# A change to a kernel

A Trainium2 kernel in raw Bass. Each change is traced through the code before it is run; then its result is given, and at the end why.

## The inputs

From the reference program:

~~~python
D_MODEL = 1024
BATCH = 1
SEQ = 256
DEPTH = 1
DEC_BATCH = 1
DEC_SEQ = 512
PAST_LEN = 128
DIFF_HEADS = 4
DIFF_HEAD_DIM = 64
DIFF_WIDTH = DIFF_HEADS * 2 * DIFF_HEAD_DIM
NA_HEADS = 8
NA_HEAD_DIM = 64
NA_WIDTH = NA_HEADS * NA_HEAD_DIM
GRID_W = 64
NA_WIN_ROWS = 8
NA_WIN_COLS = 16
NA_QCB = NA_WIN_COLS
NA_KCB = 2 * NA_WIN_COLS
NA_NCB = GRID_W // NA_QCB
GATE_WIDTH = 2 * D_MODEL
IN_SPLITS = [DIFF_WIDTH, 2 * DIFF_WIDTH, 3 * DIFF_WIDTH, 3 * DIFF_WIDTH + NA_WIDTH, 3 * DIFF_WIDTH + 2 * NA_WIDTH, 3 * DIFF_WIDTH + 3 * NA_WIDTH]
IN_WIDTH = 3 * DIFF_WIDTH + 3 * NA_WIDTH + GATE_WIDTH
T5_BUCKETS = 32
T5_MAX_DIST = 128
Q_BLOCK = 128
N_EXPERTS = 16
EXPERT_FF = 2816
CAPACITY_FACTOR = 2
EPS = 1e-6
kernel_name = "hybrid_diffattn_natten_ec_encoder"
_drawn_inputs = setup_inputs
def setup_inputs(seed: int = 0) -> dict:
    key = jax.random.key(seed)
    ks = jax.random.split(key, 24)
    f32 = jnp.float32
    def nrm(k, shape, scale):
        return scale * jax.random.normal(k, shape, f32)
    def gain(k, shape):
        return 1.0 + 0.02 * jax.random.normal(k, shape, f32)
    return {
        "x_prompt": nrm(ks[0], (BATCH, SEQ, D_MODEL), 1.0),
        "x_sample": nrm(ks[1], (DEC_BATCH, DEC_SEQ, D_MODEL), 1.0),
        "norm1_g": gain(ks[2], (DEPTH, D_MODEL)),
        "w_in": nrm(ks[3], (DEPTH, D_MODEL, IN_WIDTH), D_MODEL ** -0.5),
        "diff_q_norm": gain(ks[4], (DEPTH, DIFF_HEAD_DIM)),
        "diff_k_norm": gain(ks[5], (DEPTH, DIFF_HEAD_DIM)),
        "lambda_q1": nrm(ks[6], (DEPTH, DIFF_HEAD_DIM), 0.1),
        "lambda_k1": nrm(ks[7], (DEPTH, DIFF_HEAD_DIM), 0.1),
        "lambda_q2": nrm(ks[8], (DEPTH, DIFF_HEAD_DIM), 0.1),
        "lambda_k2": nrm(ks[9], (DEPTH, DIFF_HEAD_DIM), 0.1),
        "diff_subln_g": gain(ks[10], (DEPTH, 2 * DIFF_HEAD_DIM)),
        "rel_bias": nrm(ks[11], (T5_BUCKETS, DIFF_HEADS), 0.2),
        "na_q_norm": gain(ks[12], (DEPTH, NA_HEAD_DIM)),
        "na_k_norm": gain(ks[13], (DEPTH, NA_HEAD_DIM)),
        "na_rpb": nrm(ks[14], (DEPTH, NA_HEADS, 2 * NA_WIN_ROWS - 1, 2 * NA_WIN_COLS - 1), 0.2),
        "w_branch_diff": nrm(ks[15], (DEPTH, DIFF_WIDTH, D_MODEL), DIFF_WIDTH ** -0.5),
        "w_branch_na": nrm(ks[16], (DEPTH, NA_WIDTH, D_MODEL), NA_WIDTH ** -0.5),
        "w_out": nrm(ks[17], (DEPTH, D_MODEL, D_MODEL), D_MODEL ** -0.5),
        "norm2_g": gain(ks[18], (DEPTH, D_MODEL)),
        "w_router": nrm(ks[19], (DEPTH, D_MODEL, N_EXPERTS), D_MODEL ** -0.5),
        "w_expert_gate": nrm(ks[20], (DEPTH, N_EXPERTS, D_MODEL, EXPERT_FF), D_MODEL ** -0.5),
        "w_expert_up": nrm(ks[21], (DEPTH, N_EXPERTS, D_MODEL, EXPERT_FF), D_MODEL ** -0.5),
        "w_expert_down": nrm(ks[22], (DEPTH, N_EXPERTS, EXPERT_FF, D_MODEL), EXPERT_FF ** -0.5),
    }
def setup_inputs(seed=0):
    import zlib
    import numpy as np
    out = dict(_drawn_inputs(seed))
    spreads = {}
    factors = {'norm1_g': 2.838,
     'diff_q_norm': 4.521,
     'diff_k_norm': 3.909,
     'lambda_q1': 3.732,
     'lambda_k2': 8.0,
     'diff_subln_g': 4.205,
     'na_q_norm': 8.0,
     'na_k_norm': 8.0,
     'na_rpb': 2.69,
     'norm2_g': 3.677}
    for name, (base, spread) in spreads.items():
        noise = np.random.default_rng([zlib.crc32(name.encode()), seed]).standard_normal(out[name].shape)
        drawn = base * np.exp(spread * noise) if base else spread * noise
        out[name] = __import__('jax').numpy.asarray(drawn.astype(out[name].dtype))
    for name, factor in factors.items():
        out[name] = (out[name] * factor).astype(out[name].dtype)
    return out
~~~

## The kernel

This version passes the check below. Parts that the changes do not touch are left out, as marked.

~~~python
import math
from contextlib import ExitStack
import concourse.bass as bass
from concourse import mybir
P = 128
D = 1024
SP_, SS = 256, 512
N = SP_ + SS
NT = N // P
KD = D // P
HW = 512
FF = 2816
E = 16
HF = FF // 2
QF = FF // 4
# ... lines 16 to 20 left out
LAM0 = 0.8 - 0.6 * math.exp(0.0)
# ... lines 22 to 33 left out
AX = mybir.AxisListType
C_ID, C_TOK, C_SLOT, C_POW = 0, 128, 134, 198
C_W = C_POW + 64
R_G1, R_GAIN, R_G2, R_RT = 0, KD, KD + 8, 2 * KD + 8
R_W = R_RT + KD * E
UNIT = 4 * 512
CHUNKS = []
for _stage, _kinds in (("pd", ("q", "k", "v")), ("pn", ("q", "k", "v")),
                       ("g", ("gate_d0", "br_d0", "gate_d1", "br_d1", "gate_n0", "br_n0", "gate_n1", "br_n1")),
                       ("o", ("out0", "out1"))):
    for _kind in _kinds:
        _at = CHUNKS[-1][2] + CHUNKS[-1][3] if CHUNKS else 0
        CHUNKS.append((_stage, _kind, _at, 1 if _kind[:2] == "br" else 2))
# ... lines 47 to 52 stand in the diff
    XU += [("gate", _q, 0), ("gate", _q, 1)]
    if _q == 2:
        XU += [("down", 0, _c) for _c in range(4)]
# ... lines 56 to 62 left out
def after(kind, part, c=1):
# ... lines 64 to 72 left out
def encoder(nc, x_prompt, x_sample, x_turned, w_in, vectors, lambdas, bias_diff, bias_prompt, bias_sample, w_branch_diff, w_branch_na,
            w_out, norm2_g, w_expert_gate, w_expert_up, w_expert_down, consts, y_prompt, y_sample):
    ctx = ExitStack()
    with ctx:
# ... lines 77 to 79 left out
        def sem(name):
            return ctx.enter_context(nc.semaphore(name))
        cst = at("cst", 0, C_W)
        rows = at("rows", 264, R_W)
        small = at("small", 416, 320)
        wrt_v = rows[:, R_RT:R_RT + KD * E].rearrange("p (k e) -> p k e", k=KD)
# ... lines 86 to 93 left out
        hTh = at("hT_high", 7104, 6144, dt=F32R).rearrange("p (k n) -> p k n", k=KD)
        hTl = at("hT_low", 13248, 6144, dt=F32R).rearrange("p (k n) -> p k n", k=KD)
        wraw = at("w_raw", 19392, 2 * UNIT).rearrange("p (b k n) -> p b k n", b=2, k=4)
        wh = at("w_high", 23488, 2 * UNIT, dt=F32R).rearrange("p (b k n) -> p b k n", b=2, k=4)
        wl = at("w_low", 27584, 2 * UNIT, dt=F32R).rearrange("p (b k n) -> p b k n", b=2, k=4)
        qT = at("qT", 31680, 3072).rearrange("p (c n) -> p c n", c=4)
        kT = [at(f"kT{r}", off, 3072).rearrange("p (c n) -> p c n", c=4) for r, off in enumerate((34752, 49280))]
# ... lines 101 to 112 left out
        xT = at("xT", 31680, KD * N).rearrange("p (k n) -> p k n", k=KD)
        junk = at("junk", 37824, 1024)
        lamv = at("lamv", 49024, 256).rearrange("p (v d) -> p v d", v=4)
# ... lines 116 to 142 left out
        xTh = at("xT_high", 25536, KD * CAP, dt=F32R)
        xTl = at("xT_low", 26304, KD * CAP, dt=F32R)
# ... lines 145 to 151 left out
        ident = cst[:, C_ID:C_ID + 128]
        tokid = cst[:, C_TOK:C_TOK + NT]
        slot1 = cst[:, C_SLOT:C_SLOT + 64]
        mhalf = cst[:, C_POW:C_POW + 64]
# ... lines 156 to 164 left out
        lam = small[:, 160:164]
        gains = rows[:, R_GAIN:R_GAIN + 8]
        g1 = rows[:, R_G1:R_G1 + KD]
        g2 = rows[:, R_G2:R_G2 + KD]
# ... lines 169 to 173 left out
        zero = small[0:E, 169:170]
        aff = small[:, 200:296].rearrange("p (t e) -> p t e", t=NT)
        PS = ctx.enter_context(nc.psum_tensor("PS", [P, 8, 512], F32))
# ... lines 177 to 184 stand in the diff
        s_vst = [sem(f"values_stored{half}") for half in range(2)]
        s_vw = [sem(f"value_windows_loaded{i}") for i in range(2)]
        s_pha = sem("act_done_with_stage")
        s_phd = sem("dve_done_with_stage")
        s_dv = sem("dve_chain")
        s_lam = sem("lambda_sums_ready")
        s_lae = sem("lambda_exps_ready")
        w_loaded = [sem(f"unit_loaded{b}") for b in range(2)]
        w_high = sem("unit_high_ready")
        w_split = sem("unit_split_ready")
        w_prod = sem("unit_tile_products")
        x_loaded = [sem(f"x_unit_loaded{b}") for b in range(RAWS)]
        x_high = sem("x_unit_high_ready")
        x_split = sem("x_unit_split_ready")
        x_used = sem("x_unit_used")
        sems = {}
        def S(stage, name):
            k = f"{stage}_{name}"
            if k not in sems:
                sems[k] = sem(k)
            return sems[k]
# ... lines 206 to 221 left out
        def product_done(eng, chunk, t):
            eng.wait_ge(w_prod, NT * (chunk[2] + chunk[3] - 1) + t + 1)
        OUT = UNITS - 4
        def out_done(eng, t, c):
            eng.wait_ge(w_prod, NT * OUT + 2 * OUT_ORDER.index((t, c)) + 2)
        def out_bank(t, c):
            return OUT_ORDER.index((t, c)) % 2
        def second_unit(br):
            return [c[2] for c in CHUNKS if c[0] == {"diff": "pn", "na": "g"}[br]][0] + 1
        def split_slot(n):
            return (wh_o[:, n - OUT - 2], wl_o[:, n - OUT - 2]) if n >= OUT + 2 else (wh[:, n % 2], wl[:, n % 2])
# ... lines 233 to 236 left out
        def _(sp):
            def src_of(stage, kind, u):
                if kind[:2] == "br":
                    return {"d": w_branch_diff, "n": w_branch_na}[kind[3]][int(kind[4])]
                if stage == "o":
                    return w_out[int(kind[3]), u]
                if stage == "g":
                    return w_in[6 + {"d": 0, "n": 2}[kind[5]] + int(kind[6]), u]
# ... lines 245 to 254 stand in the diff
                for u in range(max(u0, 2), u0 + nu):
                    sp.wait_ge(w_split, u - 1)
                    load_unit(u, src_of(stage, kind, u - u0))
                if kind == "gate_d0":
                    grid = v_dram.rearrange("(r c) n -> r c n", c=GW)
                    for half in range(2):
                        for t in range(2 + 2 * half, 4 + 2 * half):
                            sp.wait_ge(S("pn", "pused"), 2 * NT + V_ORDER["pn"].index(t) + 1)
                            sp.dma_start(v_dram[(t - 2) * P:(t - 1) * P, :], vv[:, t, :]
                                         ).then_inc(s_vst[half], 16)
                    for half, j in ((0, 0), (0, 1), (1, 0), (1, 1), (0, 2), (0, 3), (1, 2), (1, 3)):
                        c0 = WINDOWS[j]
                        sp.wait_ge(s_vst[max(half, j // 2)], 32)
                        sp.dma_start(vw[j // 2][:, j % 2, half, :], grid[4 * half:4 * half + 4, c0:c0 + 32, :]
                                     ).then_inc(s_vw[j // 2], 16)
                if kind == "out0":
                    sp.wait_ge(S("g", "yn_t"), NT)
                    for t in range(NT):
                        sp.dma_start(xv[:, t, :], xsrc(x_prompt, x_sample, t)).then_inc(s_x[t], 16)
            stage_done(sp, 6)
            sp.wait_ge(S("o", "m_t"), 2 * NT)
            sp.wait_ge(w_high, UNITS)
            with sp.Fori(0, E) as e:
                for w, (kind, q, c) in enumerate(XU):
                    sp.wait_ge(x_split, e * NXU + w + 1)
                    b = w % RAWS
                    if kind == "down":
                        f0, nf = DT[c]
                        src = w_expert_down[e, q, :, f0 * D:(f0 + nf) * D]
                        dst = xraw[:, b, 0:nf * D]
                    else:
                        src = (w_expert_gate if kind == "gate" else w_expert_up)[e, q, c]
                        dst = xraw[:, b, 0:4 * QF]
                    sp.dma_start(dst, src).then_inc(x_loaded[b], 16)
        @block.gpsimd
        def _(pool):
# ... lines 291 to 293 left out
                pool.dma_start(bias[:, h % 2, :], bias_diff[h]).then_inc(s_b[h % 2], 16)
            def load_prompt(i):
                pool.dma_start(bias_p[i], bias_prompt[i]).then_inc(S("na", f"bias_prompt{i}"), 16)
# ... lines 297 to 305 stand in the diff
            rsqrt(nrs, nss, NT, S("n1", "ss"), 1, S("n1", "rs"))
            def norm_rs(stage, jobs, w):
                for j in range(jobs):
                    rsqrt(rs[:, j % 4, 0:w], ss[:, j % 4, 0:w], w, S(stage, "ss"), j + 1, S(stage, "rs"))
            norm_rs("pd", 12, 8)
# ... lines 311 to 318 left out
            norm_rs("pn", 12, 8)
# ... lines 320 to 329 left out
            def parts(r, r3, t0, nt):
# ... lines 331 to 336 left out
                for m in range(3):
# ... lines 338 to 340 left out
                    if m < 2:
                        i.then_inc(S("rt", "pool"), 1)
                        pool.wait_ge(S("rt", "pool"), chain[0] + 1)
                        g.tensor_tensor(r, r, part, ALU.subtract).then_inc(S("rt", "pool"), 1)
# ... lines 345 to 354 left out
            for w in range(2):
                n = unit_width(w)
                pool.wait_ge(x_high, w + 1)
                nc.gpsimd.tensor_tensor(xl[:, w, 0:n], xraw[:, w, 0:n], xh[:, w, 0:n].bitcast(F32), ALU.subtract
# ... lines 359 to 366 left out
            def scatter(e):
                pool.wait_ge(S("x", "ye"), e + 2)
                for y, rows, idx in ((y_sample, ye[0:CS, :], idxs), (y_prompt, ye[CS:CAP, :], idxp)):
                    pool.indirect_dma_start(y, bass.IndirectOffsetOnAxis(ap=idx[:, e + 1:e + 2], axis=0), rows, None,
                                            compute_op=ALU.add).then_inc(S("x", "scattered"), 16)
                pool.wait_ge(S("x", "scattered"), 32 * (e + 1))
                pool.sem_inc(S("x", "ye_free"), 1)
            pool.sem_inc(S("x", "ye_free"), 2)
# ... lines 375 to 388 left out
            scatter(E - 1)
            pool.wait_ge(S("x", "xe"), 16 * (E + 1))
        @block.tensor
# ... lines 392 to 398 stand in the diff
                return mm(out, sl, mh, start=False, stop=last)
            def transposes(stage, jt, src, done):
                if jt >= 2:
                    pe.wait_ge(S(stage, "tev"), jt - 1)
                for c in range(4):
                    i = nc.tensor.transpose(PS[:, 6 + jt % 2, c * P:(c + 1) * P], src[:, c * P:(c + 1) * P], ident)
# ... lines 405 to 407 left out
            def chunk_product(chunks, c, u, t, sh, sl, bank_free):
                stage, kind, u0, nu = chunks[c]
                n = u0 + u
                tile = V_ORDER[stage][t] if kind == "v" else t
                if t == 0:
                    pe.wait_ge(w_split, n + 1)
                if u == 0:
                    bank_free(c, t)
                for k in range(4):
                    i = split_product(PS[:, t, :], sh[:, 4 * u + k, tile * P:(tile + 1) * P],
                                      sl[:, 4 * u + k, tile * P:(tile + 1) * P], wh[:, n % 2, k], wl[:, n % 2, k],
                                      u == 0 and k == 0, u == nu - 1 and k == 3)
                i.then_inc(w_prod, 1)
            def after_attention(br, t):
                pe.wait_ge(S(br, "biased" if t < 4 else "aT"), len(ATT[br]))
            def project(stage, before):
                chunks = [c for c in CHUNKS if c[0] == stage]
                steps = chunk_steps(chunks)
                def bank_free(c, t):
                    if c > 0:
# ... lines 428 to 444 stand in the diff
                        transposes(stage, jt, qn[:, jt % 2, :], "tr")
                        jt += 1
            def attend(br, stage, following):
                pe.wait_ge(S(stage, "tev"), 2 * NT)
# ... lines 449 to 452 left out
                for step in range(len(L) + 5):
                    if step < len(L):
# ... lines 455 to 458 left out
                        for m in range(nm):
# ... lines 460 to 462 left out
                            keys = kT[r][half, c, t0 * P:(t0 + nt) * P]
                            if br == "na" and t0 == 2:
                                keys = kT[r][:, c, SP_:N].rearrange("p (r c) -> p r c", c=GW)[
# ... lines 466 to 494 left out
                            i = nc.tensor.transpose(PS[:, 4 + a % 2, c * P:(c + 1) * P],
                                                    maps[:, a % 4, 0, c * P:(c + 1) * P], ident)
                        i.then_inc(S(br, "tr"), 1)
# ... lines 498 to 506 stand in the diff
                if c > 0:
                    kind = chunks[c - 1][1]
                    pe.wait_ge(S("g", "sig" if kind[:4] == "gate" else "mul"), NT * ((c - 1) // 2) + t + 1)
                else:
                    after_attention("na", t)
            def transpose_merged(j):
                t, q = j % NT, j // NT
                if j == 0:
                    pe.wait_ge(S("g", "tev"), 2 * NT)
                    pe.wait_ge(S("g", "mul"), 3 * NT)
                elif j >= NT:
                    pe.wait_ge(S("g", "mul"), 3 * NT + t + 1)
                if j >= 2:
                    pe.wait_ge(S("o", "tev"), j - 1)
# ... lines 521 to 524 left out
            for n, (c, u, t) in enumerate(chunk_steps(chunks)):
# ... lines 526 to 533 left out
                if kind == "gate_n1" and u == 1:
                    transpose_merged(t)
                if kind[:2] == "br" and u == 0 and t == 0:
                    pe.wait_ge(S("g", "tev"), NT if kind[3] == "d" else 2 * NT)
                sh, sl = (yTh, yTl) if kind[:2] == "br" else (hTh, hTl)
                if n >= START_EARLY:
# ... lines 540 to 543 left out
            def out_product(t, c, u, ks=range(4)):
# ... lines 545 to 548 left out
                if t == 0:
                    pe.wait_ge(w_split, OUT + 2 * c + u + 1)
                if c == 0:
                    pe.wait_ge(S("o", "tev"), u * NT + t + 1)
# ... lines 553 to 557 left out
                if ks[-1] == 3:
                    i.then_inc(w_prod, 1)
# ... lines 560 to 562 left out
            def transpose_x(t, halves=(0, 1)):
                for q in halves:
                    pe.wait_ge(S("o", "added"), OUT_ORDER.index((t, q)) + 1)
                    if t > 0:
                        pe.wait_ge(S("n2", "tev"), 2 * (t - 1) + q + 1)
# ... lines 568 to 573 left out
            def router_logits(t, ks=range(KD)):
# ... lines 575 to 577 left out
                for k in ks:
                    if k % 4 == 0:
                        pe.wait_ge(*((S("n2", "tev"), 2 * t + k // 4 + 1) if (t, k) != (NT - 1, 4) else
# ... lines 581 to 584 left out
            def transpose_aff(t):
                pe.wait_ge(S("rt", "aff"), t + 1)
                pe.wait_ge(*((S("rt", "copied"), t - 1) if t >= 2 else (S("o", "tev"), 2 * NT)))
# ... lines 588 to 666 left out
            xT = [a.rearrange("p (k s) -> p k s", k=KD) for a in (xTh, xTl)]
            hT = [a.rearrange("p (f s) -> p f s", f=FT) for a in (hidh, hidl)]
            with pe.Fori(0, E) as e:
                for w, (kind, q, c) in enumerate(XU):
                    b = w % SPLITS
                    pe.wait_ge(x_split, e * NXU + w + 1 + RAWS)
                    if kind == "down":
# ... lines 674 to 677 left out
                        for f in range(nf):
                            g = f0 + f
                            for half in range(2):
                                cols = slice(half * 512, (half + 1) * 512)
                                i = split_product(PS[0:CAP, 4 + half, :], hT[0][:, g, :], hT[1][:, g, :],
                                                  uh[:, f, cols], ul[:, f, cols], q == 0 and g == 0,
                                                  q == 1 and g == FT - 1)
                    else:
# ... lines 686 to 689 left out
                        for k in range(4):
                            for half in range(2):
                                cols = slice(half * QC, (half + 1) * QC)
                                i = split_product(PS[0:CAP, b0 + half, 0:QC], xT[0][:, 4 * c + k, :],
                                                  xT[1][:, 4 * c + k, :], uh[:, k, cols], ul[:, k, cols],
# ... lines 695 to 713 left out
        def _(act):
            a_ = nc.scalar.activation
            unit = [0]
# ... lines 717 to 738 stand in the diff
                    act.wait_ge(S("n1", "sq"), t)
                a_(junk, xv[:, t, :], ACT.Square, accum_out=nss[:, t:t + 1]).then_inc(S("n1", "sq"), 1)
# ... lines 741 to 748 stand in the diff
                a_(sq[:, j % 2, :], src, ACT.Square, scale=scale).then_inc(S(stage, "sq"), 1)
            def evac_t(stage, jt, g0):
                c, t = divmod(jt, NT)
                act.wait_ge(S(stage, "tr"), jt + 1)
                src = PS[:, 6 + jt % 2, :].rearrange("p (c n) -> p c n", c=4)
                gain = gains[:, g0 + c:g0 + c + 1]
                if c == 0 and stage == "pn" and t >= 2:
                    for row in range(2):
                        r = 2 * (t - 2) + row
                        into = qT[:, :, SP_:N].rearrange("p c (j r q) -> p c r j q", j=4, r=8)[:, :, r]
                        i = a_(into, src.rearrange("p c (r j q) -> p c r j q", r=2, j=4)[:, :, row], ACT.Copy,
                               scale=gain)
                elif c == 0:
                    i = a_(qT[:, :, t * P:(t + 1) * P], src, ACT.Copy, scale=gain)
                else:
                    for r in range(2):
                        rows = slice(64 * r, 64 * r + 64)
                        i = a_(kT[r][rows, :, t * P:(t + 1) * P], src[rows], ACT.Copy, scale=gain[rows])
                i.then_inc(S(stage, "tev"), 1)
            def project(stage, g0):
                chunks = [c for c in CHUNKS if c[0] == stage]
                jt = 0
                for c, (_, kind, u0, nu) in enumerate(chunks):
                    split_units(u0 + nu + 1)
                    for t in range(NT):
                        j = NT * c + t
# ... lines 775 to 786 stand in the diff
                            square("yd", t, y_tok["diff"][:, t, :])
                    if kind != "v":
                        split_units(u0 + nu + 2)
                act.wait_ge(S(stage, "tev"), 2 * NT)
                act.sem_inc(s_pha, 1)
            def attend(br):
# ... lines 793 to 795 left out
                for step in range(len(L) + 5):
                    a = step
                    if step == len(L) + 1:
                        split_units(second_unit(br) + 1)
                    if a < len(L):
                        n = L[a][3] * P
                        act.wait_ge(S(br, "biased"), a + 1)
                        for m in range(nm):
                            v = maps[:, a % 4, m, 0:n]
                            i = a_(v, v, ACT.Exp, bias=mx[:, a % 4, m:m + 1], scale=-1.0,
# ... lines 806 to 808 left out
                    if 0 <= a < len(L):
# ... lines 810 to 813 left out
                        a_(turned[:, a % 2, 0:n], PS[:, 4 + a % 2, 0:n], ACT.Copy).then_inc(S(br, "aT"), 1)
                    a = step - 5
                    if br == "diff" and a >= 0:
                        h, qt, t0, nt = L[a]
                        act.wait_ge(S(br, "pv"), a + 1)
                        a_(y_tok[br][:, t0 + qt, h * P:(h + 1) * P], PS[:, 6 + a % 2, 0:P], ACT.Copy,
                           scale=ri[:, a % 8, 0:1]).then_inc(S(br, "out"), 1)
                act.wait_ge(S(br, "aT"), len(L))
                act.sem_inc(s_pha, 1)
            act.wait_ge(S("n1", "rs"), 1)
# ... lines 824 to 828 left out
            def high_t(stage, jt, dst, signal, val, gain=None):
                act.wait_ge(signal, val)
                src = PS[:, 6 + jt % 2, :].rearrange("p (c n) -> p c n", c=4)
                if len(dst.shape) == 4:
                    src = PS[:, 6 + jt % 2, :].rearrange("p (c r q) -> p c r q", c=4, r=8)
# ... lines 834 to 839 left out
            for c, (_, kind, u0, nu) in enumerate(chunks):
                split_units(u0 + nu + 1)
                if kind[:4] == "gate":
                    half = int(kind[6])
                    for t in range(NT):
# ... lines 845 to 847 left out
                        elif kind == "gate_n0":
                            dst = yTh[:, :, cols] if t < 2 else window_order(yTh[:, :, SP_:N])[:, :, t - 2]
# ... lines 850 to 855 left out
                        dst = mm_[:, t, half * 512:(half + 1) * 512] if kind[5] == "d" else sg_n[:, t, :]
                        a_(dst, PS[:, t, :], ACT.Sigmoid, scale=nrs[:, t:t + 1]).then_inc(S("g", "sig"), 1)
# ... lines 858 to 862 left out
            act.sem_inc(s_pha, 1)
# ... lines 864 to 866 left out
            act.wait_ge(w_split, UNITS)
            def square_x(t):
# ... lines 869 to 871 left out
                a_(tn[:, t % 2, :], xv[:, t, :], ACT.Square, accum_out=nss2[:, t:t + 1]).then_inc(S("n2", "sq"), 1)
            def turned_x(t, halves=(0, 1)):
                for q in halves:
# ... lines 875 to 877 left out
                    a_(tT[:, t % 2, 4 * q:4 * q + 4, :], PS[:, 2 + q, :].rearrange("p (k n) -> p k n", k=4), ACT.Copy
                       ).then_inc(S("n2", "tev"), 1)
# ... lines 880 to 901 left out
            def unit_high(e, w):
# ... lines 903 to 905 left out
                a_(xh[:, w % SPLITS, 0:n], xraw[:, w % RAWS, 0:n], ACT.Copy).then_inc(x_high, 1)
# ... lines 907 to 912 left out
            def misc_high(what, j, n, bank):
                act.wait_ge(S("x", "misc"), n)
                c0, w = (j * 4 * CAP, 4 * CAP) if what == "tokens" else (HR[j % 3][0] * CAP, HR[j % 3][1] * CAP)
                dst = xTh if what == "tokens" else hidh
                a_(dst[:, c0:c0 + w], PS[:, bank, 0:w], ACT.Copy).then_inc(S("x", "misc_high"), 1)
            for q in range(PRE):
                misc_high("tokens", q, q + 1, 6 + q)
            def expert_body(e, last):
                for u in range(NXU):
                    if u == 0:
                        act.wait_ge(x_used, e * NXU + SPLITS)
                        act.wait_ge(S("x", "ye_free"), e + 1)
                        a_(ye.rearrange("p (h d) -> p h d", h=2), PS[0:CAP, 4:6, :], ACT.Copy,
                           scale=gate_s[:, bass.ds(e, 1)]).then_inc(S("x", "ye"), 1)
                    kind, q, c = XU[u]
                    if kind == "gate" and c == 1:
# ... lines 929 to 931 left out
                        a_(sg.rearrange("p (h f) -> p h f", h=2), PS[0:CAP, 0:2, 0:QC], ACT.Silu
# ... lines 933 to 939 left out
                    elif not last:
# ... lines 941 to 946 left out
            a_(ye.rearrange("p (h d) -> p h d", h=2), PS[0:CAP, 4:6, :], ACT.Copy,
               scale=gate_s[:, E:E + 1]).then_inc(S("x", "ye"), 1)
        @block.vector
        def _(dve):
            v = nc.vector
            def link(ins):
                chain_count[0] += 1
                ins.then_inc(s_dv, 1)
                dve.wait_ge(s_dv, chain_count[0])
            unit = [0]
            def low(out, src, high):
                return v.tensor_tensor(out, src, high.bitcast(F32), ALU.subtract)
# ... lines 959 to 997 stand in the diff
                    dve.wait_ge(S(stage, "qn"), j - 3)
                link(v.tensor_reduce(ss[:, j % 4, 0:heads], sq[:, j % 2, :].rearrange("p (h d) -> p h d", h=heads),
                                     AX.X, ALU.add))
                mean_eps(ss[:, j % 4, 0:heads], ss[:, j % 4, 0:heads], hd, S(stage, "ss"))
            def scale_q(stage, j, dst, src, heads, hd):
                dve.wait_ge(S(stage, "rs"), j + 1)
                r = rs[:, j % 4, 0:heads].unsqueeze(2).to_broadcast((P, heads, hd))
                return v.tensor_tensor(dst.rearrange("p (h d) -> p h d", h=heads),
                                       src.rearrange("p (h d) -> p h d", h=heads), r, ALU.mult
                                       ).then_inc(S(stage, "qn"), 1)
            def scale_proj(stage, j):
# ... lines 1009 to 1012 left out
                v.scalar_tensor_tensor(qn[:, j % 2, :].rearrange("p (h d) -> p h d", h=8),
                                       PS[:, j % NT, :].rearrange("p (h d) -> p h d", h=8), nrs[:, j % NT:j % NT + 1],
                                       r, ALU.mult, ALU.mult).then_inc(S(stage, "qn"), 1)
                dve.wait_ge(S(stage, "qn"), j + 1)
                dve.sem_inc(S(stage, "pused"), 1)
# ... lines 1018 to 1021 left out
                    scale_q("yd", t - 1, y, y, 4, 128)
                if t == NT - 1:
                    y = y_tok["diff"][:, t, :]
                    scale_q("yd", t, y, y, 4, 128)
# ... lines 1026 to 1034 stand in the diff
                                scale_proj(stage, j - 1)
                        else:
                            tile = V_ORDER[stage][t]
                            product_done(dve, chunks[c], t)
                            v.tensor_scalar(vv[:, tile, :], PS[:, t, :], nrs[:, tile:tile + 1], None, ALU.mult
                                            ).then_inc(S(stage, "pused"), 1)
                            if stage == "pn":
# ... lines 1042 to 1047 stand in the diff
            def attend(br):
                L = ATT[br]
                nm = 2 if br == "diff" else 1
                maps = sT if br == "diff" else s_na
                for step in range(len(L) + 5):
                    a = step
                    if step == len(L) + 1:
                        split_units(second_unit(br) + 1)
                    if a < len(L):
# ... lines 1057 to 1061 left out
                        elif qt == 0 and br == "na":
# ... lines 1063 to 1067 left out
                        for m in range(nm):
                            i = v.tensor_tensor_reduce(
                                out=maps[:, a % 4, m, 0:n], in0=PS[:, nm * (a % (4 // nm)) + m, 0:n],
                                in1=table,
                                scale=-1.0, scalar=3.0e38, op0=ALU.add, op1=ALU.min,
# ... lines 1073 to 1079 left out
                    if br == "diff" and 0 <= a < len(L):
                        n = L[a][3] * P
                        dve.wait_ge(S(br, "exp"), a + 1)
                        link(v.reciprocal(ri[:, a % 8, :], sm[:, a % 4, :]))
# ... lines 1084 to 1089 left out
                    if br == "na" and 0 <= a < len(L):
                        h, qt, t0, nt = L[a]
                        dve.wait_ge(S(br, "pv"), a + 1)
                        v.tensor_scalar(y_tok[br][:, t0 + qt, h * 64:(h + 1) * 64], PS[:, 6 + a % 2, 0:64],
                                        ri[:, a % 8, 0:1], None, ALU.mult).then_inc(S(br, "out"), 1)
                dve.wait_ge(S(br, "out"), len(L))
                dve.sem_inc(s_phd, 1)
            dve.wait_ge(S("n1", "rs"), 1)
# ... lines 1098 to 1101 left out
            def low_t(stage, jt, dl, dh, gain=None):
                dve.wait_ge(S(stage, "high"), jt + 1)
                src = PS[:, 6 + jt % 2, :].rearrange("p (c n) -> p c n", c=4)
                if len(dl.shape) == 4:
                    src = PS[:, 6 + jt % 2, :].rearrange("p (c r q) -> p c r q", c=4, r=8)
# ... lines 1107 to 1111 left out
                i.then_inc(S(stage, "tev"), 1)
            def merged_low(j):
                t, q = j % NT, j // NT
                dst = (slice(None), slice(4 * q, 4 * q + 4), slice(t * P, (t + 1) * P))
                low_t("o", j, hTl[dst], hTh[dst])
            chunks = [c for c in CHUNKS if c[0] == "g"]
            for c, (_, kind, u0, nu) in enumerate(chunks):
# ... lines 1119 to 1129 left out
                if kind[:2] == "br":
                    half = int(kind[4])
                    for t in range(NT):
# ... lines 1133 to 1135 left out
                        if kind[3] == "d":
                            v.tensor_tensor(m, m, PS[:, t, :], ALU.mult).then_inc(S("g", "mul"), 1)
                        else:
                            g = sg_n[:, t, :]
                            link(v.tensor_tensor(g, g, PS[:, t, :], ALU.mult))
                            v.tensor_tensor(m, m, g, ALU.add).then_inc(S("g", "mul"), 1)
# ... lines 1142 to 1145 left out
            dve.sem_inc(s_phd, 1)
# ... lines 1147 to 1149 left out
            v.tensor_tensor(wrt_v, wrt_v, g2.unsqueeze(2).to_broadcast((P, KD, E)), ALU.mult).then_inc(S("rt", "weights"), 1)
# ... lines 1151 to 1153 left out
            def add_x(t, c):
# ... lines 1155 to 1158 left out
                v.tensor_tensor(xs, xs, PS[:, out_bank(t, c), :], ALU.add).then_inc(S("o", "added"), 1)
# ... lines 1160 to 1166 left out
            def softmax(t):
# ... lines 1168 to 1170 left out
                v.tensor_tensor(rmx[:, r], rmx[:, r], nrs2[:, r], ALU.mult).then_inc(S("rt", "shift"), 1)
                dve.wait_ge(S("rt", "exp"), t + 1)
                link(v.reciprocal(rrs[:, r], rsm[:, r]))
                v.tensor_scalar(aff[:, t, :], aff[:, t, :], rrs[:, r], None, ALU.mult).then_inc(S("rt", "aff"), 1)
# ... lines 1175 to 1180 left out
            def ranks(out, sel, cum, w):
                link(v.tensor_tensor(sel, out, zero.to_broadcast((E, w)), ALU.is_lt))
                link(v.tensor_tensor_scan(cum, one.to_broadcast((E, w)), sel, 0.0, ALU.mult, ALU.add))
                v.tensor_tensor(cum, cum, sel, ALU.mult).then_inc(S("rt", "rank"), 1)
# ... lines 1185 to 1245 left out
            for r in range(CS // 8):
                top_round(r == 0, SP_, N, work)
                if r == 0:
                    dve.sem_inc(x_split, 1)
# ... lines 1250 to 1264 left out
            def unit_low(e, w):
                n = unit_width(w)
                dve.wait_ge(x_high, e * NXU + w + 1)
                low(xl[:, w % SPLITS, 0:n], xraw[:, w % RAWS, 0:n], xh[:, w % SPLITS, 0:n]).then_inc(x_split, 1)
            def misc_low(what, j, n, n_high, bank):
# ... lines 1270 to 1272 left out
                low(dl[:, c0:c0 + w], PS[:, bank, 0:w], dh[:, c0:c0 + w]).then_inc(S("x", "misc_read"), 1)
# ... lines 1274 to 1346 left out
def kernel(**inputs):
# ... lines 1348 to 1362 left out
    vectors = np.zeros((P, R_W), np.float32)
    vectors[:, R_G1:R_G1 + KD] = one["norm1_g"].reshape(KD, P).T
    for i, name in enumerate(("diff_q_norm", "diff_k_norm", "diff_subln_g", "na_q_norm", "na_k_norm")):
        vectors[:, R_GAIN + i] = np.tile(one[name], P // one[name].shape[0])
# ... lines 1367 to 1386 left out
~~~

## The check

Each version is built for the chip and then run in the instruction-level simulator with its race detector on. The run must end, and the outputs must be finite and agree with the reference within bounds. A version can fail by a data race, a semaphore race, a deadlock, NaN or inf, wrong values, a read of memory that it has not written, or a refusal by the build. The simulator fills memory that was never written with NaN and refuses most reads of bytes that still belong to an earlier tile. The race detector takes semaphore waits and drains, with what follows from them, as order. Queue order serves between TensorE's matmuls and transposes, except in the row-tile case below; on another engine it does not order a compute instruction's write after an earlier compute instruction's read, whatever the distance. It also counts as data races, when nothing orders them, two engines on one PSUM bank and 32-partition quadrant, reads included; two matmuls from different row tiles of one tiling mode into one bank and quadrant; and two Pool instructions in which different Q7 cores both read or both write the same 16 partitions, the cores being counted from each operand's start partition. A wait on an engine's compute instruction covers its earlier compute instructions. Most reads of SBUF or PSUM bytes last written under another tensor's name are refused, padding included.

## Change 1, to the kernel above

~~~diff
--- before.py
+++ after.py
@@ -47,6 +47,7 @@
 UNITS = CHUNKS[-1][2] + CHUNKS[-1][3]
 OUT_ORDER = [(0, 0), (1, 0), (0, 1), (1, 1)] + [(_t, _c) for _t in range(2, NT) for _c in range(2)]
 START_EARLY = 5
+LAG = {"pd": 3, "pn": 2}
 V_ORDER = {"pd": [0, 1, 2, 3, 4, 5], "pn": [2, 3, 4, 5, 0, 1]}
 XU = []
 for _q in range(4):
@@ -177,8 +178,9 @@
         t_dram = nc.dram_tensor("t_dram", [N, D], F32, kind="Internal").ap()
         v_dram = nc.dram_tensor("v_dram", [SS, HW], F32, kind="Internal").ap()
         s_x = [sem(f"x_loaded{t}") for t in range(NT)]
-        s_xT = [sem(f"xT_loaded{i}") for i in range(4)]
+        s_xT = {i: sem(f"xT_loaded{i}") for i in range(2, 4)}
         s_cst = sem("constants_loaded")
+        s_rows = sem("vectors_loaded")
         s_lamv = sem("lambdas_loaded")
         s_kz = sem("keys_zeroed")
         s_b = [sem(f"bias_loaded{b}") for b in range(2)]
@@ -245,10 +247,14 @@
                 return w_in[{"pd": 0, "pn": 3}[stage] + "qkv".index(kind), u]
             def load_unit(n, src):
                 sp.dma_start(wraw[:, n % 2], src.rearrange("p (k c) -> p k c", k=4)).then_inc(w_loaded[n % 2], 16)
-            for u in range(2):
-                for i in (2 * u, 2 * u + 1):
-                    sp.dma_start(xT[:, 2 * i:2 * i + 2, :], x_turned[:, 2 * i:2 * i + 2, :]).then_inc(s_xT[i], 16)
-                load_unit(u, src_of("pd", "q", u))
+            sp.dma_start(rows, vectors).then_inc(s_rows, 16)
+            first = src_of("pd", "q", 0).rearrange("p (k c) -> p k c", k=4)
+            for k in range(4):
+                sp.dma_start(xT[:, k, :], x_turned[:, k, :]).then_inc(S("n1", f"xT_loaded{k}"), 16)
+                sp.dma_start(wraw[:, 0, k], first[:, k]).then_inc(S("n1", f"w_loaded{k}"), 16)
+            for i in range(2, 4):
+                sp.dma_start(xT[:, 2 * i:2 * i + 2, :], x_turned[:, 2 * i:2 * i + 2, :]).then_inc(s_xT[i], 16)
+            load_unit(1, src_of("pd", "q", 1))
             for t in range(NT):
                 sp.dma_start(xv[:, t, :], xsrc(x_prompt, x_sample, t)).then_inc(s_x[t], 16)
             for stage, kind, u0, nu in CHUNKS:
@@ -297,9 +303,13 @@
             def load_sample(h):
                 pool.wait_ge(S("na", "biased"), 4 * (h % 2) + 4 if h < 2 else 16 + 4 * (h - 1))
                 pool.dma_start(bias_w[:, h % 2, :], bias_sample[h]).then_inc(S("na", f"bias_sample{h % 2}"), 16)
+            pool.wait_ge(S("n1", "tev"), 4)
+            pool.dma_start(cst, consts).then_inc(s_cst, 16)
+            pool.dma_start(lamv, lambdas).then_inc(s_lamv, 16)
+            pool.wait_ge(S("n1", "tev"), KD)
             load_diff(0)
             load_diff(1)
-            pool.wait_ge(s_cst, 32)
+            pool.wait_ge(s_cst, 16)
             def rsqrt(out, in_, w, wait, val, done):
                 pool.wait_ge(wait, val)
                 nc.gpsimd.tensor_tensor(out, in_, mhalf[:, 0:w], ALU.pow).then_inc(done, 1)
@@ -392,7 +402,6 @@
         def _(pe):
             mm = nc.tensor.matmul
             pe.sem_inc(x_used, SPLITS)
-            pe.wait_ge(s_cst, 32)
             def split_product(out, sh, sl, mh, ml, first, last):
                 mm(out, sh, mh, start=first, stop=False)
                 mm(out, sh, ml, start=False, stop=False)
@@ -428,17 +437,25 @@
                         pe.wait_ge(S(stage, "pused"), NT * (c - 1) + t + 1)
                     elif before is not None:
                         after_attention(before, t)
-                    elif t == 0:
-                        pe.wait_ge(S("n1", "tev"), 4)
+                if before is None:
+                    for k in range(4):
+                        pe.wait_ge(S("n1", "tev"), k + 1)
+                        pe.wait_ge(S("n1", "w_low"), k + 1)
+                        for t in range(NT):
+                            i = split_product(PS[:, t, :], hTh[:, k, t * P:(t + 1) * P], hTl[:, k, t * P:(t + 1) * P],
+                                              wh[:, 0, k], wl[:, 0, k], k == 0, False)
+                            if k == 3:
+                                i.then_inc(w_prod, 1)
+                    pe.wait_ge(s_cst, 16)
                 done_at, jt = [], 0
                 for n, (c, u, t) in enumerate(steps):
                     if before is None and (c, u, t) == (0, 1, 0):
                         pe.wait_ge(S("n1", "tev"), KD)
-                    if before is None or n >= START_EARLY:
+                    if n >= (NT if before is None else START_EARLY):
                         chunk_product(chunks, c, u, t, hTh, hTl, bank_free)
                     if u == 1 and c < 2:
                         done_at.append(n)
-                    while jt < len(done_at) and n >= done_at[jt] + 2:
+                    while jt < len(done_at) and n >= done_at[jt] + LAG[stage]:
                         if jt == 0 and before is not None:
                             pe.wait_ge(S(before, "out"), len(ATT[before]))
                         pe.wait_ge(S(stage, "qn"), jt + 1)
@@ -498,9 +515,9 @@
                     if step >= len(L):
                         chunk_product(chunks, 0, 0, step - len(L), hTh, hTl, lambda c, t: after_attention(br, t))
             project("pd", None)
-            pe.wait_ge(s_kz, 2)
             attend("diff", "pd", "pn")
             project("pn", "diff")
+            pe.wait_ge(s_kz, 2)
             attend("na", "pn", "g")
             chunks = [c for c in CHUNKS if c[0] == "g"]
             def g_bank_free(c, t):
@@ -717,22 +734,22 @@
             def split_units(upto):
                 while unit[0] < min(upto, UNITS):
                     n = unit[0]
-                    act.wait_ge(w_loaded[n % 2], 16 * (n // 2 + 1))
+                    act.wait_ge(w_loaded[n % 2], 16 * ((n + 1) // 2))
                     if n >= OUT + 2:
                         act.wait_ge(s_phd, 6)
                     elif n >= 2:
                         act.wait_ge(w_prod, NT * (n - 1))
                     a_(split_slot(n)[0], wraw[:, n % 2], ACT.Copy).then_inc(w_high, 1)
                     unit[0] += 1
-            for dst, src in ((rows, vectors), (cst, consts)):
-                act.dma_start(dst, src).then_inc(s_cst, 16)
-            act.dma_start(lamv, lambdas).then_inc(s_lamv, 16)
-            act.wait_ge(s_cst, 32)
+            act.wait_ge(s_rows, 16)
             for k in range(KD):
-                act.wait_ge(s_xT[k // 2], 16)
+                act.wait_ge(*((S("n1", f"xT_loaded{k}"), 16) if k < 4 else (s_xT[k // 2], 16)))
                 a_(hTh[:, k, :], xT[:, k, :], ACT.Copy, scale=g1[:, k:k + 1]).then_inc(S("n1", "high"), 1)
-                if k % 4 == 3:
-                    split_units(k // 4 + 1)
+                if k < 4:
+                    act.wait_ge(S("n1", f"w_loaded{k}"), 16)
+                    a_(wh[:, 0, k], wraw[:, 0, k], ACT.Copy).then_inc(S("n1", "w_high"), 1)
+            unit[0] = 1
+            split_units(2)
             for t in range(NT):
                 act.wait_ge(s_x[t], 16)
                 if t > 0:
@@ -741,8 +758,6 @@
             act.wait_ge(S("n1", "sq"), NT)
             act.wait_ge(S("n1", "high"), KD)
             act.sem_inc(s_pha, 1)
-            act.wait_ge(s_lam, 1)
-            a_(lam[:, 2:4], lam[:, 0:2], ACT.Exp).then_inc(s_lae, 1)
             def square(stage, j, src, scale=1.0):
                 if j >= 2:
                     act.wait_ge(S(stage, "ss"), j - 1)
@@ -775,12 +790,15 @@
                         if c < 2:
                             product_done(act, chunks[c], t)
                             square(stage, j, PS[:, t, :], nrs[:, t:t + 1])
-                        if jt <= j - 2 and jt < 2 * NT:
+                        if jt <= j - LAG[stage] and jt < 2 * NT:
                             evac_t(stage, jt, g0)
                             jt += 1
                     while c == 1 and jt < 2 * NT:
                         evac_t(stage, jt, g0)
                         jt += 1
+                    if stage == "pd" and c == 1:
+                        act.wait_ge(s_lam, 1)
+                        a_(lam[:, 2:4], lam[:, 0:2], ACT.Exp).then_inc(s_lae, 1)
                     if kind == "v" and stage == "pn":
                         act.wait_ge(S("pn", "ss"), 2 * NT)
                         for t in range(NT):
@@ -959,39 +977,44 @@
             def split_units(upto):
                 while unit[0] < min(upto, UNITS):
                     n = unit[0]
-                    dve.wait_ge(w_high, n + 1)
+                    dve.wait_ge(w_high, n)
                     high, lows = split_slot(n)
                     low(lows, wraw[:, n % 2], high).then_inc(w_split, 1)
                     unit[0] += 1
             dve.sem_inc(x_split, RAWS - 1)
-            dve.wait_ge(s_cst, 32)
+            dve.wait_ge(s_rows, 16)
             def mean_eps(out, in_, w, done):
                 return v.tensor_scalar(out, in_, 1.0 / w, EPS, ALU.mult, ALU.add).then_inc(done, 1)
             for k in range(KD):
                 dve.wait_ge(S("n1", "high"), k + 1)
                 v.scalar_tensor_tensor(hTl[:, k, :], xT[:, k, :], g1[:, k:k + 1], hTh[:, k, :].bitcast(F32), ALU.mult,
                                        ALU.subtract).then_inc(S("n1", "tev"), 1)
-                if k % 4 == 3:
-                    split_units(k // 4 + 1)
+                if k < 4:
+                    dve.wait_ge(S("n1", "w_high"), k + 1)
+                    low(wl[:, 0, k], wraw[:, 0, k], wh[:, 0, k]).then_inc(S("n1", "w_low"), 1)
+            dve.wait_ge(S("n1", "w_low"), 4)
+            dve.sem_inc(w_split, 1)
+            unit[0] = 1
+            split_units(2)
             dve.wait_ge(S("n1", "sq"), NT)
             mean_eps(nss, nss, D, S("n1", "ss"))
             dve.wait_ge(S("n1", "tev"), KD)
             dve.sem_inc(s_phd, 1)
-            for r in range(2):
-                v.memset(kT[r][64 * (1 - r):64 * (2 - r)], 0.0).then_inc(s_kz, 1)
-            dve.wait_ge(s_lamv, 16)
-            for m in range(2):
-                i = v.tensor_tensor(lamv[:, 2 * m, :], lamv[:, 2 * m, :], lamv[:, 2 * m + 1, :], ALU.mult)
-            link(i)
-            for m in range(2):
-                i = v.tensor_reduce(lam[:, m:m + 1], lamv[:, 2 * m, :], AX.X, ALU.add)
-            i.then_inc(s_lam, 1)
-            dve.wait_ge(s_lam, 1)
+            dve.wait_ge(s_cst, 16)
             for c, s_ in ((0, 0.125), (2, 1.0 - LAM0), (3, 0.125)):
                 i = v.tensor_scalar(gains[:, c:c + 1], gains[:, c:c + 1], s_, None, ALU.mult)
-            dve.wait_ge(s_lae, 1)
-            link(v.scalar_tensor_tensor(lam[:, 0:1], lam[:, 3:4], LAM0, lam[:, 2:3], ALU.subtract,
-                                        ALU.subtract))
+            def lambda_sums():
+                dve.wait_ge(s_lamv, 16)
+                for m in range(2):
+                    i = v.tensor_tensor(lamv[:, 2 * m, :], lamv[:, 2 * m, :], lamv[:, 2 * m + 1, :], ALU.mult)
+                link(i)
+                for m in range(2):
+                    i = v.tensor_reduce(lam[:, m:m + 1], lamv[:, 2 * m, :], AX.X, ALU.add)
+                i.then_inc(s_lam, 1)
+            def lambda_factor():
+                dve.wait_ge(s_lae, 1)
+                link(v.scalar_tensor_tensor(lam[:, 0:1], lam[:, 3:4], LAM0, lam[:, 2:3], ALU.subtract,
+                                            ALU.subtract))
             def reduce_sq(stage, j, heads, hd):
                 dve.wait_ge(S(stage, "sq"), j + 1)
                 if j >= 4:
@@ -1026,9 +1049,12 @@
             def project(stage):
                 chunks = [c for c in CHUNKS if c[0] == stage]
                 for c, (_, kind, u0, nu) in enumerate(chunks):
-                    split_units(u0 + nu + 1)
+                    if (stage, c) != ("pd", 0):
+                        split_units(u0 + nu + 1)
                     for t in range(NT):
                         j = NT * c + t
+                        if (stage, c, t) == ("pd", 0, 3):
+                            split_units(u0 + nu + 1)
                         if c < 2:
                             reduce_sq(stage, j, 8, 64)
                             if t > 0:
@@ -1042,6 +1068,10 @@
                                 norm_y(t)
                     if c < 2:
                         scale_proj(stage, NT * c + NT - 1)
+                        if stage == "pd":
+                            (lambda_sums, lambda_factor)[c]()
+                        else:
+                            v.memset(kT[c][64 * (1 - c):64 * (2 - c)], 0.0).then_inc(s_kz, 1)
                         split_units(u0 + nu + 2)
                 dve.wait_ge(S(stage, "pused"), 3 * NT)
                 dve.sem_inc(s_phd, 1)
~~~

### Trace

1. Hunks in order.
- Constants: `LAG = {"pd": 3, "pn": 2}`.
- Semaphores: `s_xT` keeps indices 2 and 3, and `s_rows` is new.
- SP: loads `rows`, then xT slices 0–3 alternating with four quarters of `wraw[:, 0]` on new semaphores, then xT pairs 2 and 3, then unit 1.
- Pool: loads `cst` and `lamv` after `tev` 4, and the bias after `tev` KD.
- PE: moves its `s_cst` wait behind unit 0's products, multiplies unit 0 quarter by quarter into banks 0–5, uses `LAG[stage]` for transposes, and moves `s_kz` to before `attend("na")`.
- ACT: new `w_loaded` count, unit 0 split by quarters on `n1_w_high`, evacuation lag `LAG[stage]`, and the lambda exp moved after pd chunk 1.
- DVE: waits on `w_high` at `n`, unit 0 lows on `n1_w_low`, `sem_inc(w_split, 1)`, lambda work in functions, kT memsets moved into stage pn, and one `split_units` call moved to t == 3.

2. `w_loaded`. Unit 0 no longer increments `w_loaded[0]`. The wait is `16 * ((n + 1) // 2)`: n=1 gives 16 on slot 1 (first load), n=2 gives 16 on slot 0 (first load there), n=3 gives 32 on slot 1, and n=4 gives 32 on slot 0. These match the loads issued.

3. Reuse of unit 0's buffers. Is `wraw[:, 0]` reloaded early? SP waits `w_split` 1 for u=2. DVE raises it after `dve.wait_ge(S("n1", "w_low"), 4)`, and each low waited for its ACT high, so both readers are done. For `wh[:, 0]`, ACT at n=2 waits `w_prod` 6, which the k == 3 products supply (six increments). That is the old total for unit 0.

4. Startup reads. ACT waits `s_rows` 16 before using g1, as does DVE. ACT waits per slice for xT and per quarter for the weights. The first transpose needs `ident` from `cst`, and PE waits `s_cst` 16 after unit 0's products. Pool issues `cst` at `tev` 4, which does not depend on PE. No cycle forms there.

5. Gains and lambdas. DVE scales the gains before any `qn`. PE's transposes wait on `qn` and ACT's evacuations wait on `tr`, so ACT sees scaled gains. `lambda_sums` waits `s_lamv`; ACT's exp waits `s_lam`; `lambda_factor` waits `s_lae`. DVE reaches the sums after chunk 0 and the factor after chunk 1, which matches ACT's place after its chunk 1 evacuations.

6. kT zeros. `v.memset(kT[c][64 * (1 - c):64 * (2 - c)], 0.0)` in stage pn gives `s_kz` its two increments before `attend("na")`. Diff attention reads `kT[r][half, c, ...]`. The lines defining `half` are left out, so whether diff touches the unwritten rows cannot be settled here. ACT's evacuation writes the other 64 partitions of each kT, so the memsets do not overlap it.

7. Does the longer lag fit the two-bank transpose ring in pd? PE's step numbers, taken unit by unit as the `w_prod` formula implies: chunk 0 u=0 is n 0–5, u=1 is n 6–11; chunk 1 u=0 is n 12–17, u=1 is n 18–23. `done_at` for chunk 0 is 6, 7, 8, 9, 10, 11. With `n >= done_at[jt] + LAG[stage]`, transposes jt=0..5 come at n=9..14.

Each one first runs `if jt >= 2: pe.wait_ge(S(stage, "tev"), jt - 1)`. So jt=4 at n=13 needs `tev` 3, and jt=5 at n=14 needs `tev` 4, meaning evacuations 0–3.

ACT runs one evacuation per j when `jt <= j - LAG[stage]`, after `product_done` and `square`. So evacuation 0 is at j=3, 1 at j=4, 2 at j=5, and evacuation 3 at j=6.

8. Can ACT reach the evacuation at j=6? There c=1, t=0, and `product_done` waits `NT * (chunk[2] + chunk[3] - 1) + t + 1` = 6 * (2 + 2 - 1) + 0 + 1 = 19 on `w_prod`.

Six increments come from the early unit 0 block, and steps n=6..14 add nine, so PE has posted 15 when it stands at jt=5. PE cannot go to n=15 until `tev` is 4, ACT cannot raise `tev` to 4 until `w_prod` is 19, and only PE increments `w_prod`. The two wait on each other for ever.

The hidden body of `chunk_steps` does not help: each step posts one product, and 15 are posted at n=14.

9. Check against the earlier constant 2. Then jt=5 came at n=13 needing `tev` 4, and ACT's evacuation 3 was at j=5, which needs `w_prod` 6 * 1 + 5 + 1 = 12, posted at n=11. The old version closes, and stage pn keeps 2. The stall belongs to pd alone. No other line shown increments `pd_tev`; it comes only from `evac_t`.

10. `w_high` elsewhere. ACT now sets `unit[0] = 1` without raising `w_high`, so `split_units` gives UNITS - 1 increments in total. DVE's wait was shifted to n, but SP still has `sp.wait_ge(w_high, UNITS)` before the expert loop. No printed line supplies the missing increment; unit 0's highs go to `S("n1", "w_high")`, a separate semaphore named `n1_w_high`. SP would stop there, no in-loop expert load would be issued, and the expert loop would starve.

11. DVE's moved `split_units(3)` at t == 3 needs `w_high` 2, which ACT gives at the start of chunk 0 after `w_prod` 6. This place holds.

12. Weighing. Two waits cannot be satisfied on any schedule: the PE–ACT cycle in stage pd around jt=5, met first, and SP's `w_high` count one short, met later. No unordered access was found ahead of them; the unseen `half` concerns diff attention, after the first stall. The forecast is that the kernel hangs in the first projection stage.

Verdict before the run: it deadlocks (chance of passing: 3 in 100).

### Result

The version deadlocked.

~~~text
DeadlockException: Deadlock detected!
simulate(): machine quiescent with 48 timeline(s) still parked — deadlock:
  core 0 I-1000: parked on SemWait { wait: SyncWait { sync_type: semaphore, id: 185, ant_name: Some("pd_tev"), wait_mode: sem_ge_imm, wait_value: Some(4), wait_reg: None }, receive_overhead_ns: 29 }
  core 0 I-1019: parked on DeviceAcq
~~~

## Trying a fix

Steps 7 and 8 hold: `pd_tev` at 4 is PE's transpose jt=5, posted `w_prod` 15. ACT stops even before step 8's 19, in `split_units(5)`, wanting 18. Evacuating at lag 2 keeps PE's lag. Step 10's missing `w_high` increment is supplied too. The message is cut after I-1019.

~~~diff
--- before.py
+++ after.py
@@ -749,4 +749,6 @@
                     act.wait_ge(S("n1", f"w_loaded{k}"), 16)
                     a_(wh[:, 0, k], wraw[:, 0, k], ACT.Copy).then_inc(S("n1", "w_high"), 1)
+            act.wait_ge(S("n1", "w_high"), 4)
+            act.sem_inc(w_high, 1)
             unit[0] = 1
             split_units(2)
@@ -791,5 +793,5 @@
                             product_done(act, chunks[c], t)
                             square(stage, j, PS[:, t, :], nrs[:, t:t + 1])
-                        if jt <= j - LAG[stage] and jt < 2 * NT:
+                        if jt <= j - 2 and jt < 2 * NT:
                             evac_t(stage, jt, g0)
                             jt += 1
@@ -978,5 +980,5 @@
                 while unit[0] < min(upto, UNITS):
                     n = unit[0]
-                    dve.wait_ge(w_high, n)
+                    dve.wait_ge(w_high, n + 1)
                     high, lows = split_slot(n)
                     low(lows, wraw[:, n % 2], high).then_inc(w_split, 1)
~~~

Evacuation 3 now falls at j=5, needing `w_prod` 12 and transpose 3, posted at n=12, before PE asks for `tev` 4 at n=14. Chunk 1 closes likewise. `w_high` reaches UNITS, and DVE's count matches again. The risk lies in what the stall hid: the moved kT memsets against the left-out `half`. Chance of passing: 80 in 100.

The patched version passed the check.

The run confirms that the patched version completes the check with PE's pd lag of 3 kept; it was not run on a chip. The patch cures the fault. It gives up the change's evacuation lag of 3 on ACT in stage pd. The `w_high` increment was tested together with the lag, so the run does not prove that hunk separately.

## Why change 1 failed

The two-bank ring `PS[:, 6 + jt % 2, ...]` lets PE run only two transposes ahead of ACT's evacuations. An evacuation must therefore not stand behind a product that PE issues after the transpose waiting for it. The rule comes from the code. Before the change, lag 2 on both engines kept evacuation 3 inside chunk 0.

A chip would likely hang too (not run): the semaphore waits are the same, and the Trainium skill's page on debugging hangs lists unsatisfiable waits as a cause.

The trace in hindsight. The forecast before the first run was right, and by the true cause; steps 7 and 8 decided it.

Step 10's second fault is real in the printed code: ACT raised `w_high` only UNITS - 1 times. That stall itself was never run.

Steps 7 and 8 took the order of `chunk_steps` from unseen lines, and the parked value agrees with it. Step 6's doubt about `half` is eased: the patched version leaves the moved memsets unchanged and passes.

To carry over. When the lag between a producer and its consumer around a two-slot PSUM ring is changed on either engine, recount each of the producer's waits, those around a chunk boundary included, against what the consumer must wait for before it can raise the count. When a unit leaves a counted loop, recount every wait on that loop's total.
